# A change to a kernel

A Trainium2 kernel in raw Bass. Each change is traced through the code before it is run; then its result is given, and at the end why.

## The inputs

From the reference program:

~~~python
D_MODEL = 1024
BATCH = 1
SEQ = 256
DEPTH = 2
ATTN_HEADS = 8
ATTN_HEAD_DIM = 64
ATTN_WIDTH = ATTN_HEADS * ATTN_HEAD_DIM
IDX_HEADS = 4
IDX_HEAD_DIM = 64
MAX_TOPK = 256
Q_BLOCK = 128
HGRN_HEADS = 4
HGRN_KEY_DIM = 128
HGRN_VAL_DIM = 128
HGRN_F_WIDTH = HGRN_HEADS * HGRN_KEY_DIM
HGRN_WIDTH = HGRN_HEADS * HGRN_VAL_DIM
HGRN_CHUNK = 64
D_FF = -(-8 * D_MODEL // (3 * 256)) * 256
ROPE_THETA = 10000.0
EPS = 1e-6
IN_WIDTHS = (ATTN_WIDTH, ATTN_WIDTH, ATTN_WIDTH,
             IDX_HEADS * IDX_HEAD_DIM, IDX_HEAD_DIM, IDX_HEADS,
             HGRN_F_WIDTH, HGRN_F_WIDTH, HGRN_WIDTH, HGRN_WIDTH,
             D_MODEL, D_MODEL)
D_IN = sum(IN_WIDTHS)
DEPTH_2 = 1
D_MIX = D_MODEL
ATTN_WIDTH_2 = D_MIX // 2
HEAD_DIM = 64
N_HEADS = ATTN_WIDTH_2 // HEAD_DIM
CONV_WIDTH = D_MIX - ATTN_WIDTH_2
CONV_GROUPS = CONV_WIDTH // HEAD_DIM
CONV_K = 31
D_IN_2 = 3 * ATTN_WIDTH_2 + N_HEADS + 2 * CONV_WIDTH
D_FF_2 = int(math.ceil((8 * D_MODEL / 3) / 256) * 256)
def setup_inputs(seed=0):
    out = dict(first_inputs(seed))
    for name, value in second_inputs(seed + 1).items():
        if name != "x":
            out[name + "_2"] = value
    return out
def setup_inputs(seed=0):
    import zlib
    import numpy as np
    out = dict(_drawn_inputs(seed))
    spreads = {}
    factors = {'norm_mix': 4.07,
     'norm_ffn': 4.4,
     'q_norm': 8.0,
     'k_norm': 8.0,
     'hgrn_norm': 8.0,
     'hgrn_lower_bound': 6.234,
     'conv_b_2': 64.0,
     'conv_ln_g_2': 37.312,
     'conv_ln_b_2': 200.0,
     'mix_pre_g_2': 13.019,
     'mix_post_g_2': 34.224,
     'ffn_pre_g_2': 27.312,
     'ffn_post_g_2': 36.6,
     'ada_b_2': 4.0}
    for name, (base, spread) in spreads.items():
        noise = np.random.default_rng([zlib.crc32(name.encode()), seed]).standard_normal(out[name].shape)
        drawn = base * np.exp(spread * noise) if base else spread * noise
        out[name] = __import__('jax').numpy.asarray(drawn.astype(out[name].dtype))
    for name, factor in factors.items():
        out[name] = (out[name] * factor).astype(out[name].dtype)
    return out
~~~

## The kernel

This version passes the check below. Parts that the changes do not touch are left out, as marked.

~~~python
import math
from contextlib import ExitStack
import numpy as np
import concourse.bass as bass
from concourse import mybir
F32 = mybir.dt.float32
F32R = mybir.dt.float32r
I32 = mybir.dt.int32
U8 = mybir.dt.uint8
ALU = mybir.AluOpType
ACT = mybir.ActivationFunctionType
AX = mybir.AxisListType.X
P = 128
D = 1024
T = 256
NT = T // P
KC = D // P
DH = 64
H = 8
IH = 4
TOPK = 64
RH = 4
CH = 64
# ... lines 24 to 29 stand in the diff
TAKEN = -3e38
LEVELS = (1, 2, 4, 8, 16, 32, 64)
LEVEL_BANK = (2, 3, 1, 2, 3, 0, 1, 2)
RAW = 6
SPL = 3
UC = 256
COLS = {}
for _name, _n in (("norm_mix", 16), ("norm_ffn", 16), ("hgrn_norm", 2), ("lb", 8), ("mix_pre", 8), ("mix_post", 8),
                  ("ffn_pre", 8), ("ffn_post", 8), ("ada_b", 48), ("conv_b", 4), ("ln_g", 4), ("ln_b", 4),
                  ("c", 8), ("conv_w", 4 * CONV_K), ("b_f", 1)):
    COLS[_name] = (sum(n for _, n in COLS.values()), _n)
NPAR = sum(n for _, n in COLS.values())
# ... lines 42 to 47 left out
PADW = T + CONV_K - 1
# ... lines 49 to 77 left out
UNITS = plan_units()
# ... lines 79 to 109 left out
    count, bank, last, out, free_at = {"act": 0, "dve": 0, "gu": 0}, 0, {}, [], []
# ... lines 111 to 135 left out
def build(nc, a, out):
    base = (nc.sbuf_base + 31) // 32 * 32
    def at(name, shape, dt, off_kb):
        return nc.alloc_sbuf_tensor_at(name, shape, dt, offset=base + int(off_kb * 1024))[:]
# ... lines 140 to 145 left out
    hn = at("h_norm", [P, KC, T], F32, 120)
# ... lines 147 to 204 left out
    gu = at("gu", [P, 512], F32, 187)
    gu_h = [at(f"gu_hi{i}", [P, 2, T], F32R, 189 + 2 * i) for i in range(2)]
# ... lines 207 to 213 stand in the diff
    lfa = at("f_abs", [8, T], F32, 152)
    lfm = at("f_min", [8, T], F32, 153)
# ... lines 216 to 219 left out
    yg = at("y_gained", [P, 4, 512], F32, 136)
    gain_row = [at("mixer_gain_row", [P, D], F32, 159), at("ffn_gain_row", [P, D], F32, 163)]
    gain_dram = nc.dram_tensor("gain_rows_in_dram", (2, D), F32, kind="Internal").ap()
    xn = at("x_tm_normed", [P, 4, 512], F32, 167)
    top = [base + 199 * 1024]
    def small(name, shape, dt=F32):
# ... lines 226 to 228 left out
    par = small("params", [P, NPAR])
# ... lines 230 to 232 left out
    ones = small("ones", [P, P])
# ... lines 234 to 247 left out
    gain = small("gain2", [P, 4, KC])
# ... lines 249 to 257 left out
    def pc(name, i=0, n=1):
        o = COLS[name][0] + i
        return par[:, o:o + n]
    S = [nc.alloc_psum_tensor(f"stream{i}", [P, 512], F32)[:] for i in range(4)]
    A = [nc.alloc_psum_tensor(f"steps{i}", [P, 512], F32)[:] for i in range(4)]
    sem = nc.alloc_semaphore
    class Event:
        def __init__(self, name, n=1):
            self.sem, self.n, self.seen = sem(name), n, 0
        def at(self, b, i=0):
            return self.sem, b * self.n + i + 1
        def upto(self, b):
            return self.sem, (b + 1) * self.n
# ... lines 271 to 273 left out
        def step(self):
            self.count += 1
            self.last = (self.sem, self.count)
            return self.sem, 1
        def mark(self, event):
            event.seen += 1
            self.last = (event.sem, event.seen)
            return event.sem, 1
# ... lines 282 to 289 left out
    gains_in, par_in, masks_in, out_done = sem("gains_in"), sem("params_in"), sem("masks_in"), sem("out_done")
    ones_set, cact_set = Event("ones_set"), Event("cact_set")
# ... lines 292 to 298 stand in the diff
    x_new = Event("x_updated", 4)
    y_copied = Event("y2_copied", 4)
    x2_new = Event("x2_updated", 4)
    gains_out, gain_row_in = sem("gains_written_out"), [sem("mixer_gain_row_in"), sem("ffn_gain_row_in")]
    x_turned, x_set, o_sq2, o_rs2 = Event("x_turned", 4), Event("x_tm_set", 4), Event("out_squares", 4), Event("out_rstd", 2)
    x_scaled, x_sq2, x_ms2 = Event("x_tm_scaled_by_act", 2), Event("x_tm_squares"), Event("x_tm_mean_squares")
    p_part, x_rs, x_norm, h_turned = Event("out_part", 3), Event("x_tm_rstd"), Event("x_tm_normed_set", 2), Event("h_turned", 4)
    ada_hi, ada_lo = sem("ada_hi"), sem("ada_lo")
    ada_read = Event("modulation_read", len(ADA_GROUPS))
    evac["mod"] = ada_read.sem
    gains_set, ones_rounded = Event("gains_set"), Event("ones_rounded")
    sh_hi, sh_lo, v_sig, g_silu = (Event(n) for n in ("shift_hi", "shift_lo", "value_gate_set", "shifted_silu_set"))
    i_rot, i_t, iT_set = Event("index_rotated", 2), Event("index_transposed", 2), Event("index_T_set", 2)
    s_mm, s_relu, s_used, s_sel = (Event(n, k) for n, k in (
        ("score_products", 2), ("score_relu", 2), ("relu_used", 2), ("selected", 2)))
    qk_sq, qk_ss, qk_rs, qk_rot, qk_t, qkT_set = (Event(n, k) for n, k in (
        ("qk_squares", 2), ("qk_sums", 2), ("qk_rstd", 2), ("qk_rotated", 2), ("qk_transposed", 4), ("qkT_set", 4)))
    a_lg, a_mx, a_ex, a_rd, a_rt, a_ri, a_pt, a_pte, a_pv, a_y, a_hi, a_lo = (Event(n, k) for n, k in (
        ("logits", 8), ("row_max_set", 2), ("probs_set", 8), ("row_sums_inverted", 2), ("inverses_turned", 2),
        ("inverses_set", 2), ("probs_transposed", 6),
        ("probsT_set", 6), ("attended", 2), ("y_scaled", 2), ("ya_hi_set", 2), ("ya_lo_set", 2)))
    r_k, r_m, r_lv, r_o, r_sq, r_var, r_rs, r_y, r_hi, r_lo, r_free, r_copy = (
        Event(n, k) for n, k in (
            ("keys_set", 1), ("decayed", 8),
            ("pair_products", 10), ("recurrence_out", 2), ("o_squares", 2), ("o_sum", 2), ("o_rstd", 2),
            ("yh_set", 1), ("yh_hi_set", 1), ("yh_lo_set", 1), ("pairs_taken", 5), ("blocks_copied", 3)))
    k_long, k_pack = Event("keys_decayed", 6), Event("keys_packed", 7)
    flip_set = Event("reversed_ident_set")
    r_back, r_back_set = Event("values_turned_back"), Event("values_reversed")
    r_diag, m_half = Event("diagonals_taken", 2), Event("merge_half", 2)
    g_sig, g_scaled = Event("gates_set", 2), Event("gates_scaled", 3)
    f_act, q_act, hg_act = Event("forget_set", 2), Event("hgrn_q_set", 2), Event("hgrn_gate_set", 2)
    g_mix, g_hi, g_lo = Event("mixed", 4), Event("mixed_hi", 4), Event("mixed_lo", 4)
# ... lines 332 to 338 stand in the diff
        Event(n, k) for n, k in (
            ("f_parts", 1), ("cum_set", 1), ("conv_folded", 1), ("conv_sum", 1), ("conv_mean", 1),
# ... lines 341 to 345 left out
        return next(m for m, u in enumerate(UNITS) if u[1] == b and u[2] == name and u[0] in ("tm", "tw", "fm"))
# ... lines 347 to 349 left out
        return 2048 if UNITS[m][0] in ("down", "merge", "tout") else (4 if UNITS[m][0] == "tw" else KC) * ncols(m)
    def bank(m, i=0):
# ... lines 352 to 358 stand in the diff
    sum_x, rest_x, rs_x = den[:, 0, 4:8], den[:, 1, 2:4], mx[:, 0, 0:2]
    def logit_bank(B, h):
# ... lines 361 to 371 left out
    def load_ada(sp, i):
        b, j = i // ADA_LAYER, i % ADA_LAYER
        if j == 0:
            sp.wait_ge(unit_done, UOUT[b])
            sp.wait_ge(*g_lo.at(b, 3))
        if i >= 2:
            sp.wait_ge(ada_summed, i - 1)
        sp.dma_start(ada_raw[i % 2].rearrange("p (k n) -> p k n", n=UC), block_cols(a["ada_w_2"], 0, UC * i, UC))\
            .then_inc(ada_landed[i % 2], 16)
    def load(sp, m):
        slot, done = raw[m % RAW], landed[m % RAW]
        if m >= RAW:
            sp.wait_ge(*lo_at(m - RAW))
        kind, b, name, c, w = UNITS[m]
        if kind == "merge":
            half = slot.rearrange("p (k n) -> p k n", n=UC)
            sp.dma_start(half[:, 0:4, :], block_cols(a["w_proj_attn"], b, c, w)).then_inc(done, 16)
            sp.dma_start(half[:, 4:8, :], block_cols(a["w_proj_hgrn"], b, c, w)).then_inc(done, 16)
        elif kind in ("down", "tout"):
            src = a["w_ffn_out"][b] if b < 2 else a["w_ffn_out_2"][0] if kind == "down" else a["w_o_2"][0]
            sp.dma_start(slot.rearrange("p (k n) -> p k n", n=D),
                         src.rearrange("(k p) n -> p k n", p=P)[:, 2 * name:2 * name + 2, :]).then_inc(done, 16)
        else:
            src = {"tm": "w_in", "tw": "w_in", "fm": "w_in", "out": "w_out", "gate": "w_ffn_in", "up": "w_ffn_in"}[kind]
            if b == 2:
                src = {"w_in": "w_in_2", "w_out": "w_o_2", "w_ffn_in": "w_ffn_in_2"}[src]
            ks = slice(0, KC) if kind != "tw" else slice(0, 4) if first_half(UNITS[m]) else slice(4, 8)
            sp.dma_start(slot[:, 0:held(m)].rearrange("p (k n) -> p k n", n=w),
                         block_cols(a[src], 0 if b == 2 else b, c, w)[:, ks, :]).then_inc(done, 16)
# ... lines 401 to 403 left out
    def _(sp):
# ... lines 405 to 408 left out
        sp.dma_start(con, a["consts"]).then_inc(par_in, 16)
        sp.dma_start(posi, a["positions"]).then_inc(par_in, 16)
        sp.dma_start(gqk.rearrange("p l i d -> p (l i d)"), a["gqk"]).then_inc(par_in, 16)
        for m in range(2, len(UNITS)):
            load(sp, m)
            if m == 4:
                sp.dma_start(mskf, a["masks"]).then_inc(masks_in, 16)
            if m in ADA_AFTER:
                load_ada(sp, ADA_AFTER[m])
# ... lines 418 to 424 stand in the diff
                for i in range(2):
                    sp.dma_start(gain_row[i], gain_dram[i:i + 1, :].broadcast_to([P, D]))\
                        .then_inc(gain_row_in[i], 16)
        for j in range(4):
            sp.wait_ge(*x2_new.at(1, j))
            sp.dma_start(out[P * (j // 2):P * (j // 2) + P, 512 * (j % 2):512 * (j % 2) + 512], x_tm[:, j, :])\
                .then_inc(out_done, 16)
        sp.wait_ge(out_done, 64)
    @block.tensor
    def _(pe):
# ... lines 435 to 469 left out
        def stream(count, before=None, between=None):
            for _ in range(count):
                m = cur[0]
                cur[0] += 1
                kind, b, name, _, _ = UNITS[m]
# ... lines 475 to 561 left out
        def modulation(b, g):
# ... lines 563 to 567 left out
            for n, j in enumerate(ADA_GROUPS[g]):
                pe.wait_ge(ada_lo, ADA_LAYER * b + j + 1)
                dst = S[3][:, UC * n:UC * n + UC]
# ... lines 571 to 580 stand in the diff
                mm = pe.matmul(A[0][:, 0:T], ones, hn[:, k, :], start=k == 0, stop=k == KC - 1)
            if j == 3:
                mm.then_inc(n_ms.sem, 1)
        def normed(ni, pairs=range(4)):
            return {2 * j: [n_lo.at(NTH_NORM[ni], j)] for j in pairs}
        def gained(ni, pairs=range(4)):
            return {2 * j: [x_lo.at(ni, j)] for j in pairs}
        def transposes(dst_banks, src, ev, chunks):
# ... lines 589 to 594 left out
        def attend(b, qt, free):
# ... lines 596 to 600 left out
            for n, h in enumerate(HEAD_ORDER):
# ... lines 602 to 604 left out
                o = DH * (h % 2)
                dst = logit_bank(B, h)[:, 0:n_s]
                if b == 2:
                    mm = pe.matmul(dst, qa[0:DH + H, h, qs], ka[0:DH + H, h, 0:n_s], start=True, stop=True)
                else:
                    mm = pe.matmul(dst, qT[o:o + DH, h // 2, qs], kT[o:o + DH, h // 2, 0:n_s], start=True, stop=True)
                if n % 2:
                    mm.then_inc(a_lg.sem, 1)
            yield
            n_t = 0
            for h in range(H):
                if h % 2 == 0:
# ... lines 617 to 649 left out
            yield
        def last_chunk():
# ... lines 652 to 663 stand in the diff
            for c in range(4):
                mm = pe.transpose(A[j][:, P * c:P * c + P], xT[:, 4 * (j % 2) + c, P * (j // 2):P * (j // 2) + P],
# ... lines 666 to 676 left out
        def high_parts_first():
# ... lines 678 to 684 left out
            for j in range(4):
                pairs = [(n, k) for n in range(2) for k in (2 * j, 2 * j + 1)]
# ... lines 687 to 733 left out
        def mixer(b):
            ni = 2 * b
# ... lines 736 to 741 left out
            pe.wait_ge(*n_rs.at(ni))
# ... lines 743 to 780 left out
            second = attend(b, 1, [a_y.at(b, 0)])
# ... lines 782 to 857 left out
        second = attend(2, 1, [a_pte.at(2, 1)])
        taps = last_chunk()
# ... lines 860 to 862 left out
        next(first)
        stream(1)
# ... lines 865 to 871 stand in the diff
        next(taps)
        next(second)
        pe.wait_ge(*c_fold.at(0))
        mm = pe.matmul(conv_bank[:, T:2 * T], ones, hn2[:, 0, :], start=True, stop=True)
        mm.then_inc(c_ms.sem, 1)
        next(second)
        next(second)
        stream(1)
        pe.wait_ge(*c_fold2.at(0))
        mm = pe.matmul(conv_bank[:, 0:T], ones, scr[:, 0, :], start=True, stop=True)
# ... lines 882 to 885 left out
    def _(act):
        lane = Lane("act_lane")
        cur = [0]
        act.dma_start(par, a["params"]).then_inc(gains_in, 16)
# ... lines 890 to 892 left out
        def f(out_, in_, func, **kw):
            return act.activation(out_, in_, func, **kw)
# ... lines 895 to 902 left out
        def step():
            cur[0] += 1
# ... lines 905 to 919 left out
        def rstd(dst, src, n, ev_in, ev_out, load=True):
# ... lines 921 to 923 left out
            f(dst, src, ACT.Ln, scale=1.0 / n, bias=eps[0:dst.shape[0], :]).then_inc(*lane.step())
# ... lines 925 to 928 left out
        def shifted_in(dst, m, func, event):
            act.wait_ge(*evacuated(m))
            for c in range(2):
                ins = f(dst[:, c, :], dst[:, c, :], func, bias=sbias[:, 0, c:c + 1])
                ins.then_inc(*(lane.mark(event) if c else lane.step()))
        def gained_hi(ni, g, j):
            dst = hh if ni in (0, 2) else xg_h if ni < 4 else xs_h[:, :, 0:T]
            for k in (2 * j, 2 * j + 1):
                ins = f(dst[:, k, :], xT[:, k, :], ACT.Copy, scale=g(k))
                ins.then_inc(*(lane.mark(x_hi) if k % 2 else lane.step()))
        def square(ni, j):
            f(hn[:, 2 * j:2 * j + 2, :], xT[:, 2 * j:2 * j + 2, :], ACT.Square).then_inc(*lane.mark(n_sq))
        def normed_hi(ni):
            for j in range(4):
                act.wait_ge(*n_hn.at(NTH_NORM[ni], j))
                if ni < 4:
                    f(hh[:, 2 * j:2 * j + 2, :], hn[:, 2 * j:2 * j + 2, :], ACT.Copy).then_inc(*lane.mark(n_hi))
                else:
                    for k in (2 * j, 2 * j + 1):
                        ins = f(hh[:, k, :], hn[:, k, :], ACT.Identity, bias=mod[:, 3 * (ni - 4), k:k + 1])
                        ins.then_inc(*(lane.mark(n_hi) if k % 2 else lane.step()))
# ... lines 950 to 952 left out
        def row_factor(dst, sums, rest, t, event):
            act.wait_ge(*lane.last)
            f(rest[:, t:t + 1], sums[:, 2 * t:2 * t + 1], ACT.Identity, scale=1.0 / D, bias=eps).then_inc(*lane.step())
# ... lines 956 to 969 left out
        def mixer_out():
# ... lines 971 to 986 left out
            for j in range(4):
                if j == 2:
                    act.wait_ge(*h_turned.at(0, 2))
                    for k in (4, 5):
                        f(hn2[:, k, :], A[2][:, T * (k % 2):T * (k % 2) + T], ACT.Identity, scale=gain[:, 1, k:k + 1],
                          bias=mod[:, 3, k:k + 1]).then_inc(*lane.step())
# ... lines 993 to 1002 left out
        def attend(b, qt):
# ... lines 1004 to 1006 left out
            for h in range(H):
                scale = qsc[:, H * qt + h:H * qt + h + 1] if b < 2 else SCALE
                ins = f(pr[:, h, 0:n_s], pr[:, h, 0:n_s], ACT.Exp, scale=scale, bias=mx[:, qt, h:h + 1],
# ... lines 1010 to 1070 left out
        def wide_evac(dst, c=0):
            for t in range(NT):
                how = dict(scale=rs_t[:, t:t + 1]) if scaled_after(UNITS[here()]) else {}
                ins = f(dst[:, t, :], bank(here(), t)[:, c:c + dst.shape[2]], ACT.Copy, **how)
                ins.then_inc(*(emptied() if t == NT - 1 else lane.step()))
        def mixer(b, x_ready):
# ... lines 1077 to 1126 left out
            for qt in range(NT):
# ... lines 1128 to 1131 left out
                for i in range(2):
                    src = (A[2 + i] if qt == 0 else A[i]).rearrange("p (c t) -> p c t", c=2)
                    ins = f(rel.rearrange("p (c i) t -> p i c t", i=2)[:, i, :, 0:n_s], src[:, :, 0:n_s], ACT.Relu,
# ... lines 1135 to 1160 left out
            first, second = attend(b, 0), attend(b, 1)
# ... lines 1162 to 1186 left out
            def pack(i):
                h = 2 ** i
                for t in range(NT):
                    src, dst = (x.rearrange("p c (n two h) -> p c n two h", two=2, h=h)[:, :, :, t, :] for x in (hk[:, t], kp[i % 2]))
                    ins = f(dst, src, ACT.Copy)
# ... lines 1192 to 1240 left out
            for i in range(2):
                act.wait_ge(*r_var.at(b, i))
                f(halves[i], A[i], ACT.Ln, scale=1.0 / P, bias=eps).then_inc(*lane.step())
# ... lines 1244 to 1273 left out
        for j in range(4):
            act.wait_ge(*x_new.at(1, j))
            gained_hi(4, lambda k: gain[:, 0, k:k + 1], j)
            if j:
                square(4, j - 1)
        square(4, 3)
# ... lines 1280 to 1289 stand in the diff
        tick(2)
        act.preload_act_table_set("natural_log_exp_and_others")
        unit_in()
        z = bank(here())[0:8, 0:T]
        bf = pc("b_f")[0:8, :]
        f(lfa, z, ACT.Abs, bias=bf).then_inc(*lane.step())
# ... lines 1296 to 1298 left out
        f(lfa, lfa, ACT.Ln, bias=1.0).then_inc(*lane.mark(c_f))
# ... lines 1300 to 1305 left out
        f(qa[DH:DH + H], ident[DH:DH + H, DH:DH + H].unsqueeze(2).broadcast_to([H, H, T]), ACT.Copy).then_inc(*lane.step())
        act.wait_ge(*c_cum.at(0))
        f(ka[DH:DH + H], lfa.unsqueeze(1).broadcast_to([H, H, T]), ACT.Copy, scale=-1.0 / SCALE).then_inc(*lane.mark(c_rows))
        act.wait_ge(*n_lo.upto(NTH_NORM[4]))
        for i, dst in enumerate((qa, ka)):
            for j in range(2):
                step()
                unit_in()
                for n in range(2):
                    ins = f(dst[0:DH, 4 * j + n:4 * j + 4:2, :], b2(here())[DH * n:DH * n + DH], ACT.Copy)
                    ins.then_inc(*(emptied() if n else lane.step()))
# ... lines 1317 to 1324 left out
        first, second = attend(2, 0), attend(2, 1)
        next(first)
        for j in range(2):
            step()
            unit_in()
            f(v[:, :, UC * j:UC * j + UC], b2(here()), ACT.Copy).then_inc(*emptied())
# ... lines 1331 to 1350 stand in the diff
            f(cv[:, c, :], cv[:, c, :], ACT.Silu, bias=pc("ln_b", c)).then_inc(*lane.mark(c_act))
            act.wait_ge(*lane.last)
            f(yc_h[:, c, :], cv[:, c, :], ACT.Copy).then_inc(*lane.mark(c_hi))
# ... lines 1354 to 1361 left out
    def _(dve):
        lane = Lane("dve_lane")
        cur = [0]
        tt, ts_, stt = dve.tensor_tensor, dve.tensor_scalar, dve.scalar_tensor_tensor
# ... lines 1366 to 1375 left out
        def step():
            cur[0] += 1
# ... lines 1378 to 1380 left out
        def tick(n=1):
            for _ in range(n):
# ... lines 1383 to 1386 left out
        def unit_in(m=None):
            dve.wait_ge(unit_done, (here() if m is None else m) + 1)
# ... lines 1389 to 1397 stand in the diff
               xs_h[:, :, T:T + 2].bitcast(F32), ALU.subtract).then_inc(*lane.mark(sh_lo))
        def shifted_evac(dst, i, done):
# ... lines 1400 to 1402 left out
            for c in range(2):
                ins = dve.tensor_copy(sbias[:, i, c:c + 1], bank(here(), c)[:, T:T + 1])
                ins.then_inc(*(emptied() if c and done else lane.step()))
        def gained_lo(ni, g, j):
            hi, lo = (hh, hl) if ni in (0, 2) else (xg_h, xg_l) if ni < 4 else (xs_h[:, :, 0:T], xs_l[:, :, 0:T])
            dve.wait_ge(*x_hi.at(ni, j))
# ... lines 1409 to 1417 stand in the diff
                .then_inc(*emptied())
        def normalise(ni, g, shift=None):
            def low(j):
                dve.wait_ge(*n_hi.at(NTH_NORM[ni], j))
                if shift:
                    for k in (2 * j, 2 * j + 1):
                        ins = stt(hl[:, k, :], hn[:, k, :], shift(k), hh[:, k, :].bitcast(F32), ALU.add, ALU.subtract)
                        ins.then_inc(*(lane.mark(n_lo) if k % 2 else lane.step()))
# ... lines 1426 to 1428 left out
            dve.wait_ge(*n_rs.at(ni))
            for k in range(KC):
                ins = stt(hn[:, k, :], xT[:, k, :], g(k), rs, ALU.mult, ALU.mult)
                ins.then_inc(*(lane.mark(n_hn) if k % 2 else lane.step()))
# ... lines 1433 to 1443 left out
        def modulation(b, g):
# ... lines 1445 to 1452 left out
            tt(cols, cols, pc("ada_b", first, n), ALU.add).then_inc(*lane.mark(ada_read))
        def gains(b):
            dve.wait_ge(*lane.last)
            if b == 0:
                ts_(gain[:, 0, :], mod[:, 1, :], 1.0, None, ALU.add).then_inc(*lane.step())
                dve.wait_ge(*lane.last)
                tt(gain[:, 0, :], gain[:, 0, :], pc("mix_pre", 0, 8), ALU.mult).then_inc(*lane.mark(gains_set))
                return
            ts_(gain[:, 1, :], mod[:, 4, :], 1.0, None, ALU.add).then_inc(*lane.step())
            tt(gain[:, 2, :], mod[:, 2, :], pc("mix_post", 0, 8), ALU.mult).then_inc(*lane.step())
            tt(gain[:, 3, :], mod[:, 5, :], pc("ffn_post", 0, 8), ALU.mult).then_inc(*lane.step())
            dve.wait_ge(*lane.last)
            tt(gain[:, 1, :], gain[:, 1, :], pc("ffn_pre", 0, 8), ALU.mult).then_inc(*lane.mark(gains_set))
# ... lines 1466 to 1475 left out
        def qk(b, i, x):
            dve.wait_ge(*qk_sq.at(b, i))
            dve.tensor_reduce(qss[:, i, :], qsq.rearrange("p t (h d) -> p (t h) d", h=H), AX, ALU.add).then_inc(*lane.mark(qk_ss))
# ... lines 1479 to 1484 left out
            ts_(qsc, qsc, SCALE, None, ALU.mult).then_inc(*lane.step())
# ... lines 1486 to 1488 left out
            tt(x3, x3, qss[:, i, :].unsqueeze(2).broadcast_to([P, NT * H, DH]), ALU.mult).then_inc(*lane.mark(qk_rot))
        def select(b, qt):
# ... lines 1491 to 1494 left out
            for h in range(IH):
                w = iwh[:, qt, h:h + 1]
                if h == 0:
                    ts_(sc, rel[:, h, 0:n_s], w, None, ALU.mult).then_inc(*lane.step())
                else:
                    dve.wait_ge(*lane.last)
                    ins = stt(sc, rel[:, h, 0:n_s], w, sc, ALU.mult, ALU.add)
                    ins.then_inc(*lane.mark(s_used)) if h == IH - 1 else ins.then_inc(*lane.step())
            dve.wait_ge(*lane.last)
            stt(sc, seen, -NEG, sc, ALU.add, ALU.add).then_inc(*lane.step())
# ... lines 1505 to 1514 left out
            ts_(sel[:, qt, 0:n_s], sc, TAKEN, None, ALU.is_equal).then_inc(*lane.step())
            dve.wait_ge(*lane.last)
            stt(sel[:, qt, 0:n_s], sel[:, qt, 0:n_s], -NEG, seen, ALU.mult, ALU.add).then_inc(*lane.mark(s_sel))
            yield
        def attend(b, qt, bias):
            n_s = P * (qt + 1)
            B = A
            if qt:
                dve.wait_ge(*a_pt.at(b, 1))
            for n, h in enumerate(HEAD_ORDER):
                if (b, qt, n) == (2, 1, 4):
                    yield
                if n % 2 == 0:
                    dve.wait_ge(*a_lg.at(b, 4 * qt + n // 2))
                dve.tensor_tensor_reduce(pr[:, h, 0:n_s], logit_bank(B, h)[:, 0:n_s], bias,
                                            1.0, TAKEN, ALU.add, ALU.max, mx[:, qt, h:h + 1]).then_inc(*lane.step())
            dve.wait_ge(*lane.last)
            if b < 2:
                stt(mx[:, qt, :], mx[:, qt, :], -1.0, qsc[:, H * qt:H * qt + H], ALU.mult, ALU.mult).then_inc(*lane.mark(a_mx))
            else:
                ts_(mx[:, qt, :], mx[:, qt, :], -SCALE, None, ALU.mult).then_inc(*lane.mark(a_mx))
# ... lines 1536 to 1539 left out
            dve.tensor_copy(yT[:, qt].rearrange("p c (h d) -> p (c h) d", h=2), den[:, qt, :].unsqueeze(2).broadcast_to([P, H, DH]))\
# ... lines 1541 to 1566 left out
        def longer_blocks(i):
            first, second = halves(blk[i], 1)
            tt(blk[i + 1].unsqueeze(3), first, second, ALU.mult).then_inc(*lane.step())
# ... lines 1570 to 1590 left out
        def sum_ada(i):
# ... lines 1592 to 1594 left out
            ts_(acc, w[:, 0, :], cact[:, 0:1], None, ALU.mult).then_inc(*lane.step())
            for k in range(1, KC):
                dve.wait_ge(*lane.last)
                ins = stt(acc, w[:, k, :], cact[:, k:k + 1], acc, ALU.mult, ALU.add)
                ins.then_inc(*(lane.step() if k < KC - 1 else (ada_summed, 1)))
# ... lines 1600 to 1642 left out
        def mixer(b):
# ... lines 1644 to 1685 left out
            first, second = attend(b, 0, sel[:, 0, 0:P]), attend(b, 1, sel[:, 1, :])
# ... lines 1687 to 1730 left out
            tt(flip, ident[:, ::-1], ones, ALU.mult).then_inc(*lane.mark(flip_set))
# ... lines 1732 to 1790 left out
            for j in range(4):
                step()
                unit_in()
                x = xT[:, 2 * j:2 * j + 2, :].rearrange("p c t -> p (c t)")
                tt(x, bank(here()), x, ALU.add).then_inc(*emptied())
# ... lines 1796 to 1802 stand in the diff
                shift_lo(0)
            next_gain = (lambda k: gain[:, 0, k:k + 1]) if b else (lambda k: pc("norm_mix", 8 + k))
# ... lines 1805 to 1816 left out
        def setup_lb():
# ... lines 1818 to 1836 left out
            ts_(oml, lbs, -1.0, 1.0, ALU.mult, ALU.add).then_inc(*lane.mark(lb_set))
        def setup_rope():
            two_pi, parts = 2 * math.pi, []
# ... lines 1840 to 1849 left out
            for t in range(NT):
                ts_(ang[:, t, :], inv, posf[:, t:t + 1], None, ALU.mult).then_inc(*lane.step())
            for i, (dst, turn, add) in enumerate(((sinT[:, :, 32:64], 0.0, 0.0), (cosT[:, :, 0:32], 0.25, math.pi / 2))):
                k, r = rope_w[:, 1 + 2 * i], rope_w[:, 2 + 2 * i]
                dve.wait_ge(*lane.last)
                ts_(k, ang, 1 / two_pi, turn, ALU.mult, ALU.add).then_inc(*lane.step())
                dve.wait_ge(*lane.last)
                ts_(k, k, magic, magic, ALU.add, ALU.subtract).then_inc(*lane.step())
                src = ang
                for p_ in parts:
                    dve.wait_ge(*lane.last)
                    stt(r, k, -p_, src, ALU.mult, ALU.add).then_inc(*lane.step())
                    src = r
                dve.wait_ge(*lane.last)
                ts_(r, r, add, math.pi * (1 - 1e-7), ALU.add, ALU.min).then_inc(*lane.step())
                dve.wait_ge(*lane.last)
                ins = ts_(dst, r, -math.pi * (1 - 1e-7), None, ALU.max)
                ins.then_inc(*lane.mark(rope_arg)) if i else ins.then_inc(*lane.step())
        def setup_tables():
            dve.wait_ge(*rope_trig.at(0))
            dve.tensor_copy(cosT[:, :, 32:64], cosT[:, :, 0:32]).then_inc(*lane.step())
            ts_(sinT[:, :, 0:32], sinT[:, :, 32:64], -1.0, None, ALU.mult).then_inc(*lane.step())
            dve.wait_ge(*lane.last)
        dve.memset(ones, 1.0).then_inc(*lane.mark(ones_set))
# ... lines 1874 to 1882 left out
        dve.memset(upad[:, :, 0:CONV_K - 1], 0.0).then_inc(*lane.step())
        ts_(vis, vis, -NEG, None, ALU.add).then_inc(*lane.step())
        def conv(taps, chunks):
            for j in taps:
                for c in chunks:
                    o = COLS["conv_w"][0] + CONV_K * c + j
                    w, src = par[:, o:o + 1], upad[:, c, j:j + T]
                    if j == 0:
                        ts_(cv[:, c, :], src, w, pc("conv_b", c), ALU.mult, ALU.add).then_inc(*lane.step())
                    else:
# ... lines 1893 to 1898 stand in the diff
        dve.wait_ge(*v_sig.at(0))
        for c in range(2):
            ins = stt(upad[:, c, CONV_K - 1:PADW], cv[:, 2 + c, :], sbias[:, 1, c:c + 1], sgate[:, c, :], ALU.add, ALU.mult)
            ins.then_inc(*(lane.mark(v_set) if c else lane.step()))
        dve.wait_ge(*lane.last)
        conv(range(0, 1), (0, 1))
        split_ahead()
        conv(range(1, 7), (0, 1))
# ... lines 1907 to 1910 left out
        ts_(lfm, bank(m)[0:8, 0:T], pc("b_f")[0:8, :], 0.0, ALU.add, ALU.min).then_inc(*emptied())
# ... lines 1912 to 1914 left out
        for t in range(NT):
            s = slice(P * t, P * t + P)
            dve.tensor_tensor_scan(lfa[:, s], ones[0:8, :], lfm[:, s], lfa[:, P * t - 1:P * t] if t else 0.0,
                                      ALU.mult, ALU.add).then_inc(*(lane.mark(c_cum) if t else lane.step()))
            dve.wait_ge(*lane.last)
        conv(range(7, 10), (0, 1))
        tick()
        conv(range(10, 16), (0, 1))
        tick()
        unit_in()
# ... lines 1925 to 1966 stand in the diff
        tt(scr[:, 0, :], scr[:, 0, :], scr[:, 1, :], ALU.add).then_inc(*lane.mark(c_fold2))
        split_ahead()
        dve.wait_ge(*c_rs.at(0))
        for c in range(4):
            stt(cv[:, c, :], cv[:, c, :], pc("ln_g", c), rs, ALU.mult, ALU.mult).then_inc(*lane.mark(c_aff))
        for c in range(4):
            dve.wait_ge(*c_hi.at(0, c))
            tt(yc_l[:, c, :], cv[:, c, :], yc_h[:, c, :].bitcast(F32), ALU.subtract).then_inc(*lane.mark(c_lo))
# ... lines 1975 to 1982 stand in the diff
            dve.wait_ge(*gained)
            stt(x_tm[:, j, :], yg[:, j, :], rs_t[:, j // 2:j // 2 + 1], x_tm[:, j, :], ALU.mult, ALU.add)\
# ... lines 1985 to 1988 left out
        parts = [gained_out(0, 0), gained_out(0, 1)]
# ... lines 1990 to 1997 left out
        for j in range(2):
            ts_(xn[:, j, :], x_tm[:, j, :], rs_x[:, 0:1], None, ALU.mult).then_inc(*lane.mark(x_norm))
        def affine(j):
            dve.wait_ge(*h_turned.at(0, j))
            for k in (2 * j, 2 * j + 1):
                ins = ts_(hn2[:, k, :], A[j][:, T * (k % 2):T * (k % 2) + T], gain[:, 1, k:k + 1], mod[:, 3, k:k + 1],
                          ALU.mult, ALU.add)
                ins.then_inc(*(lane.mark(n_hn) if k % 2 else lane.step()))
# ... lines 2006 to 2019 left out
        parts = [gained_out(1, j) for j in range(3)]
# ... lines 2021 to 2025 left out
def _params(i):
    def cols(x):
        return np.ascontiguousarray(x).reshape(-1, P).T
    conv = np.concatenate([np.ascontiguousarray(i["conv_w_2"][0]).T.reshape(4, P, CONV_K)[c] for c in range(4)], axis=1)
    b_f = np.zeros((P, 1), np.float32)
    b_f[0:H, 0] = i["b_f_2"][0]
    parts = [cols(i[n]) for n in ("norm_mix", "norm_ffn", "hgrn_norm", "hgrn_lower_bound", "mix_pre_g_2",
# ... lines 2033 to 2074 left out
~~~

## The check

Each version is built for the chip and then run in the instruction-level simulator with its race detector on. The run must end, and the outputs must be finite and agree with the reference within bounds. A version can fail by a data race, a semaphore race, a deadlock, NaN or inf, wrong values, a read of memory that it has not written, or a refusal by the build. The simulator fills memory that was never written with NaN and refuses most reads of bytes that still belong to an earlier tile.

## Change 1, to the kernel above

~~~diff
--- before.py
+++ after.py
@@ -24,6 +24,7 @@
 FF = 2816
 FS = FF // 256
 CONV_K = 31
+PE_TAPS = 24
 SCALE = DH ** -0.5
 EPS = 1e-6
 NEG = -1e30
@@ -207,7 +208,7 @@
     gu_l = [at(f"gu_lo{i}", [P, 2, T], F32R, 193 + 2 * i) for i in range(2)]
     upad = at("conv_in", [P, 4, PADW], F32, 183)
     cv = at("conv_acc", [P, 4, T], F32, 188)
-    diag = [at(f"conv_diagonal{j}", [P, P], F32, (194, 155, 148, 124)[j // 8] + 0.5 * (j % 8)) for j in range(CONV_K)]
+    diag = [at(f"conv_diagonal{j}", [P, P], F32, (194, 155, 148, 124)[j // 8] + 0.5 * (j % 8)) for j in range(PE_TAPS)]
     yc_h = at("conv_out_hi", [P, 4, T], F32R, 148)
     yc_l = at("conv_out_lo", [P, 4, T], F32R, 155)
     sgate = at("conv_gate", [P, 2, T], F32, 192)
@@ -292,7 +293,7 @@
     rope_arg, rope_trig, lb_exp, lb_set, lb_max = (Event(n) for n in ("rope_arg", "rope_trig", "lb_exp", "lb_set", "lb_max"))
     n_sq, n_ms, n_rs, n_hn, n_hi, n_lo = (Event(n, k) for n, k in (
         ("norm_squares", 4), ("norm_sum", 1), ("norm_rstd", 1), ("norm_out", 4), ("norm_hi", 4), ("norm_lo", 4)))
-    n_fold, p_fold = Event("norm_squares_folded", 4), Event("post_squares_folded", 4)
+    n_fold = Event("norm_squares_folded")
     p_sq, p_ms, p_rs = Event("post_squares", 4), Event("post_sum"), Event("post_rstd")
     x_hi, x_lo, n_rt, rt_set = Event("x_gained_hi", 4), Event("x_gained_lo", 4), Event("rstd_turned"), Event("rstd_of_token_set")
     sg_silu, d_part = Event("gate_silu_set", 2), Event("down_part", 3)
@@ -332,7 +333,7 @@
     y_pv, y_y, y_hi, y_lo = (Event("second_" + n, 2) for n in ("attended", "y_scaled", "ya_hi_set", "ya_lo_set"))
     f_gu, f_hi, f_lo = Event("gu_set", FS), Event("gu_hi_set", FS), Event("gu_lo_set", FS)
     evac["gu"] = f_gu.sem
-    c_diag, c_tap, c_pe = Event("diagonals_set", 4), Event("last_chunk_summed"), Event("last_chunk_set")
+    c_diag, c_tap = Event("diagonals_set", 3), Event("last_chunk_summed")
     c_fold2 = Event("conv_squares_folded")
     c_rows, v_set = Event("cum_rows_set"), Event("values_set")
     c_f, c_cum, c_fold, c_ms, c_mu, c_cen, c_sq, c_var, c_rs, c_aff, c_act, c_hi, c_lo = (
@@ -352,7 +353,7 @@
         return S[BANKS[m][0][i]]
     def evacuated(m):
         return evac[evac_engine(UNITS[m])], BANKS[m][2]
-    HEAD_ORDER = (0, 2, 1, 3, 4, 6, 5, 7)
+    HEAD_ORDER = range(H)
     conv_bank = bank(UOUT[2] + 3)
     turn_bank = [bank(UOUT[2] + j) for j in range(3)]
     half_bank = [A[0], turn_bank[0]]
@@ -418,7 +419,8 @@
             if m == U0[2] + 8:
                 sp.wait_ge(*gains_set.at(1))
                 for i in range(2):
-                    sp.dma_start(gain_dram[i].rearrange("(p c) -> p c", p=P), gain[:, 2 + i, :]).then_inc(gains_out, 16)
+                    sp.dma_start(gain_dram[i].rearrange("(c p) -> p c", p=P), gain[:, 2 + i, :],
+                                 allow_slow_non_contiguous=True).then_inc(gains_out, 16)
             if m == UOUT[2] + 7:
                 sp.wait_ge(gains_out, 32)
                 sp.wait_ge(*a_pt.upto(2))
@@ -571,10 +573,9 @@
                 pe.matmul(dst, ones_r, ada_h[:, j % 4, :], start=True, stop=False)
                 pe.matmul(dst, ones_r, ada_l[:, j % 4, :], start=False, stop=True).then_inc(ada_done, 1)
         def norm_sum(ni):
-            for j in range(4):
-                pe.wait_ge(*n_fold.at(ni, j))
-                mm = pe.matmul(A[0][:, 0:T], ones, hn[:, 2 * j, :], start=j == 0, stop=j == 3)
-            mm.then_inc(n_ms.sem, 1)
+            pe.wait_ge(*n_fold.at(ni))
+            pe.matmul(A[0][:, 0:T], ones, hn[:, 0, :], start=True, stop=False)
+            pe.matmul(A[0][:, 0:T], ones, hn[:, 1, :], start=False, stop=True).then_inc(n_ms.sem, 1)
         def square_sum(ni, j):
             pe.wait_ge(*n_sq.at(ni, j))
             for k in (2 * j, 2 * j + 1):
@@ -652,12 +653,12 @@
             for e, c in BANKS[UOUT[2] + 3][1]:
                 pe.wait_ge(evac[e], c)
             pe.wait_ge(*evacuated(unit(2, "val1")))
-            for j in range(CONV_K):
+            for j in range(PE_TAPS):
                 if j % 8 == 0:
                     if j:
                         yield
                     pe.wait_ge(*c_diag.at(0, j // 8))
-                mm = pe.matmul(conv_bank[:, 0:T], diag[j], upad[:, 3, j:j + T], start=j == 0, stop=j == CONV_K - 1)
+                mm = pe.matmul(conv_bank[:, 0:T], diag[j], upad[:, 3, j:j + T], start=j == 0, stop=j == PE_TAPS - 1)
             mm.then_inc(c_tap.sem, 1)
             yield
         def turn_x(j):
@@ -865,7 +866,6 @@
         next(second)
         pe.wait_ge(*evacuated(unit(2, "v1")))
         next(first)
-        next(taps)
         next(taps)
         next(second)
         next(taps)
@@ -1280,10 +1280,10 @@
         split_ahead()
         rstd(rs, A[0][:, 0:T], D, n_ms.at(4), n_rs)
         def diagonals(n):
-            for j in range(8 * n, min(8 * n + 8, CONV_K)):
+            for j in range(8 * n, 8 * n + 8):
                 o = COLS["conv_w"][0] + CONV_K * 3 + j
                 ins = f(diag[j], ident, ACT.Copy, scale=par[:, o:o + 1])
-                ins.then_inc(*(lane.mark(c_diag) if j in (7, 15, 23, CONV_K - 1) else lane.step()))
+                ins.then_inc(*(lane.mark(c_diag) if j % 8 == 7 else lane.step()))
         tick()
         normed_hi(4)
         shifted_in(sgate, here(), ACT.Sigmoid, v_sig)
@@ -1331,20 +1331,17 @@
             if j == 0:
                 next(first)
                 next(first)
-                diagonals(3)
             split_ahead()
         next(first)
         next(second)
-        act.wait_ge(*c_tap.at(0))
-        f(cv[:, 3, :], conv_bank[:, 0:T], ACT.Identity, bias=pc("conv_b", 3)).then_inc(*lane.mark(c_pe))
         next(second)
         act.wait_ge(*gains_set.at(1))
         act.wait_ge(*c_ms.at(0))
         f(rs, conv_bank[:, T:2 * T], ACT.Copy, scale=1.0 / 512).then_inc(*lane.mark(c_mu))
         next(second)
+        next(second)
         act.wait_ge(*c_cen.at(0))
         f(scr, cv, ACT.Square).then_inc(*lane.mark(c_sq))
-        next(second)
         rstd(rs, conv_bank[:, 0:T], 512, c_var.at(0), c_rs)
         for c in range(4):
             act.wait_ge(*c_aff.at(0, c))
@@ -1389,9 +1386,6 @@
         def emptied():
             lane.last = (evac["dve"], BANKS[here()][2])
             return evac["dve"], 1
-        def fold(j, squares, done):
-            dve.wait_ge(*squares)
-            tt(hn[:, 2 * j, :], hn[:, 2 * j, :], hn[:, 2 * j + 1, :], ALU.add).then_inc(*lane.mark(done))
         def shift_lo(i):
             dve.wait_ge(*sh_hi.at(i))
             tt(xs_l[:, :, T:T + 2], mod[:, 3 * i, :].unsqueeze(2).broadcast_to([P, KC, 2]),
@@ -1409,9 +1403,13 @@
             for k in (2 * j, 2 * j + 1):
                 ins = stt(lo[:, k, :], xT[:, k, :], g(k), hi[:, k, :].bitcast(F32), ALU.mult, ALU.subtract)
                 ins.then_inc(*(lane.mark(x_lo) if k % 2 else lane.step()))
-        def squares_folded(ni, pairs=range(4)):
-            for j in pairs:
-                fold(j, n_sq.at(ni, j), n_fold)
+        def squares_folded(ni, parts=range(2)):
+            for i in parts:
+                dve.wait_ge(*n_sq.at(ni, 2 * i + 1))
+                tt(hn[:, 4 * i:4 * i + 2, :], hn[:, 4 * i:4 * i + 2, :], hn[:, 4 * i + 2:4 * i + 4, :], ALU.add).then_inc(*lane.step())
+            if 1 in parts:
+                dve.wait_ge(*lane.last)
+                tt(hn[:, 0:2, :], hn[:, 0:2, :], hn[:, 4:6, :], ALU.add).then_inc(*lane.mark(n_fold))
         def scaled_evac(dst, by=rs):
             unit_in()
             tt(dst, bank(here()).rearrange("p (c t) -> p c t", c=2), by.unsqueeze(1).broadcast_to([P, 2, T]), ALU.mult)\
@@ -1796,7 +1794,7 @@
                 gained_lo(2 * b + 1, lambda k: pc("norm_ffn", 8 * b + k), j)
                 if j < 3:
                     split_ahead()
-                squares_folded(2 * b + 1, range(j - 1, j + j // 3) if j else ())
+                squares_folded(2 * b + 1, (j - 2,) if j >= 2 else ())
             split_ahead()
             feed_forward(b)
             if b:
@@ -1893,6 +1891,24 @@
                         dve.wait_ge(lane.sem, lane.count + 1 - len(chunks))
                         ins = stt(cv[:, c, :], src, w, cv[:, c, :], ALU.mult, ALU.add)
                         ins.then_inc(*lane.step())
+        tap_done = {}
+        def tap(c, j):
+            o = COLS["conv_w"][0] + CONV_K * c + j
+            w, src = par[:, o:o + 1], upad[:, c, j:j + T]
+            if c in tap_done:
+                dve.wait_ge(*tap_done[c])
+            if j == (PE_TAPS if c == 3 else 0):
+                ts_(cv[:, c, :], src, w, pc("conv_b", c), ALU.mult, ALU.add).then_inc(*lane.step())
+            else:
+                stt(cv[:, c, :], src, w, cv[:, c, :], ALU.mult, ALU.add).then_inc(*lane.step())
+            tap_done[c] = lane.last
+        def taps_in_turn(pairs):
+            for n in pairs:
+                tap(2, n)
+                if n < 24:
+                    tap(n % 2, 19 + n // 2)
+                else:
+                    tap(3, n)
         step()
         shifted_evac(cv[:, 2:4, :], 1, True)
         dve.wait_ge(*lane.last)
@@ -1925,42 +1941,45 @@
         dve.wait_ge(*evacuated(here() - 1))
         tt(upad[:, 2:4, CONV_K - 1:PADW], bank(here()).rearrange("p (c t) -> p c t", c=2), sgate, ALU.mult)\
             .then_inc(*emptied())
-        conv(range(16, 20), (0, 1))
+        conv(range(16, 19), (0, 1))
+        dve.wait_ge(*lane.last)
+        taps_in_turn(range(0, 1))
         tick()
-        conv(range(20, 24), (0, 1))
+        taps_in_turn(range(1, 5))
         tick()
-        conv(range(24, 28), (0, 1))
+        taps_in_turn(range(5, 9))
         tick()
         first, second = (attend(2, qt, vis[:, T - P * (qt + 1):T]) for qt in range(NT))
         next(first)
-        conv(range(28, CONV_K), (0, 1))
-        conv(range(0, 4), (2,))
+        taps_in_turn(range(9, 14))
         next(first)
-        conv(range(4, 18), (2,))
+        taps_in_turn(range(14, 22))
         next(second)
         next(first)
-        conv(range(18, 22), (2,))
+        taps_in_turn(range(22, 24))
         next(first)
-        conv(range(22, 26), (2,))
+        taps_in_turn(range(24, 27))
         next(second)
-        conv(range(26, CONV_K), (2,))
+        taps_in_turn(range(27, CONV_K))
         step()
         split_ahead()
         dve.wait_ge(*lane.last)
         tt(hn2[:, 0, :], cv[:, 0, :], cv[:, 1, :], ALU.add).then_inc(*lane.step())
         dve.wait_ge(*lane.last)
         tt(hn2[:, 0, :], hn2[:, 0, :], cv[:, 2, :], ALU.add).then_inc(*lane.step())
+        dve.wait_ge(*c_tap.at(0))
+        tt(cv[:, 3, :], conv_bank[:, 0:T], cv[:, 3, :], ALU.add).then_inc(*lane.step())
         dve.wait_ge(*lane.last)
-        dve.wait_ge(*c_pe.at(0))
         tt(hn2[:, 0, :], hn2[:, 0, :], cv[:, 3, :], ALU.add).then_inc(*lane.mark(c_fold))
         next(second)
         step()
         split_ahead()
         step()
+        next(second)
+        next(second)
         dve.wait_ge(*c_mu.at(0))
         tt(cv, cv, rs.unsqueeze(1).broadcast_to([P, 4, T]), ALU.subtract).then_inc(*lane.mark(c_cen))
-        for _ in range(3):
-            next(second)
+        next(second)
         dve.wait_ge(*c_sq.at(0))
         tt(scr[:, 0:2, :], scr[:, 0:2, :], scr[:, 2:4, :], ALU.add).then_inc(*lane.step())
         dve.wait_ge(*lane.last)
@@ -1975,8 +1994,7 @@
         def gained_out(i, j):
             dve.wait_ge(gain_row_in[i], 16)
             dve.wait_ge(*o_sq2.at(i, j))
-            row = gain_row[i].rearrange("p (q c) -> p c q", c=KC)[:, 4 * (j % 2):4 * (j % 2) + 4, :]
-            tt(yg[:, j, :].rearrange("p (c q) -> p c q", c=4), A[j].rearrange("p (c q) -> p c q", c=4), row, ALU.mult).then_inc(*lane.step())
+            tt(yg[:, j, :], A[j], gain_row[i][:, 512 * (j % 2):512 * (j % 2) + 512], ALU.mult).then_inc(*lane.step())
             return lane.last
         def finished(i, j, gained):
             dve.wait_ge(*o_rs2.at(i, j // 2))
~~~

### Trace

1. Hunks in order.
- `PE_TAPS = 24`; `diag` shrinks from 31 to 24 tiles.
- `n_fold` becomes one mark per norm; `p_fold` goes.
- `c_diag` has 3 marks; `c_pe` goes.
- `HEAD_ORDER` goes from (0,2,1,3,4,6,5,7) to `range(H)`.
- The gain DMA writes DRAM as `"(c p) -> p c"`.
- `norm_sum` uses two matmuls.
- The tap loop is 24 long, with one `next(taps)` removed.
- ACT: `diagonals` loses its fourth group and the `c_pe` block, and one `next(second)` moves ahead of `c_cen`.
- DVE: `fold` goes, `squares_folded` is rewritten, and `tap`/`taps_in_turn` are added with a new schedule.
- DVE adds the PSUM part of chunk 3 itself, and two `next(second)` move before `c_mu`.
- `gained_out` reads the gain row directly.

2. Diagonals. j=0..7 lie at 194 to 198 KB, 8..15 at 155 to 159, 16..23 at 148 to 152. The fourth area at 124 is unused, and indices 24 to 30 have no remaining printed user. `j % 8 == 7` marks at 7, 15 and 23, giving counts 1, 2, 3. PE waits `c_diag.at(0, j // 8)` at j=0, 8, 16, which asks for 1, 2, 3. The calls for groups 0 to 2 are in lines left out; only `diagonals(3)` was removed.

3. Generator `taps`. It yields at j=8, at j=16 and at the end: three. Old lines 868, 869, 871 and 872 made four `next(taps)` calls for the four old yields; three remain. `mm` at j=23 has `stop=True` and increments `c_tap`, so the count matches and no StopIteration appears.

4. Norm folding. Do all eight squares reach the sum? Part 0 waits `n_sq.at(ni, 1)` and makes hn0+hn2, hn1+hn3. Part 1 waits pair 3 and makes hn4+hn6, hn5+hn7. After `dve.wait_ge(*lane.last)`, hn0 and hn1 absorb hn4 and hn5. Part 0 incremented the same lane earlier, so the count waited for contains its step as well. PE sums hn0 and hn1, and `n_fold.at(ni)` is count ni+1, against 4·ni+j+1 before. In the mixer loop j=2 gives part 0 and j=3 part 1; the old j=3 trip also waited for pair 3, so no earlier demand is placed on ACT. `normalise` overwrites hn only after `n_rs`, which follows `n_ms` on the second matmul. The sum is complete.

5. Tap coverage. Chunks 0 and 1: `conv` does 0..15, then 16..18. `taps_in_turn` with n=0 does `tap(0, 19)`, n=1 `tap(1, 19)`, n=12 `tap(0, 25)`, n=23 `tap(1, 30)`. Chunk 2 gets n=0..30 over ranges 0, 1-4, 5-8, 9-13, 14-21, 22-23, 24-26, 27-30, with no gap. Chunk 3 gets 24..30 on DVE and 0..23 on PE. Is the bias added once? Chunk 3 starts at `j == PE_TAPS`, where `ts_` adds `pc("conv_b", 3)`; the PE part adds none. Correct.

6. Dependencies among taps. Could `tap(0, 19)` read a stale `cv[:, 0]`? `dve.wait_ge(*lane.last)` stands after `conv(range(16, 19))`. Afterwards `tap_done[c]` holds the previous step of that chunk, captured directly after its increment, so a later `emptied()` cannot replace it. `tap(2, 0)` reads `upad[:, 2]`, written by the multiply that increments the evacuation semaphore. Six DVE conv instructions follow that write and the last is waited for; DVE is a strict FIFO, so the write is behind a completed later instruction. `cv[:, 2:4]` was last read by the stt making upad chunks 0 and 1, earlier on DVE.

7. The PSUM part of chunk 3. `dve.wait_ge(*c_tap.at(0))` precedes the add, whose single PSUM operand is `conv_bank[:, 0:T]`, legal for VectorE. The last `tap(3, 30)` is covered by the `lane.last` waits before it. The add is waited for before `c_fold`. PE's next write to `conv_bank`, columns T:2T, waits `c_fold`, so no bank conflict with this read. The matmul to columns 0:T waits `c_fold2`, later still. `yc_h` at 148 and `yc_l` at 155 overlay diagonals, but both follow `c_aff` or `c_hi`, hence `c_rs`, `c_fold` and `c_tap`. ACT's lost direct wait is replaced by that chain.

8. Deadlock around the mean. DVE: `c_fold`, stage 3, stages 4 and 5, wait `c_mu`, `c_cen`, stage 6, wait `c_sq`. ACT: wait `c_ms`, `c_mu`, two stages, wait `c_cen`, square. PE: wait `c_fold`, `c_ms`, two stages, `stream(1)`, wait `c_fold2`. ACT can reach `c_mu` and its third and fourth stages while DVE runs 4 and 5. A cycle needs ACT's fourth stage to want DVE's sixth. The stage bodies (lines 1010 on, and 1536 on) are left out. Totals stay six for DVE and four for ACT. No cycle is visible, though it is not fully closed.

9. Gain rows. Does the DRAM row match? `gain[p, 2+i, c]` belongs to feature 128c+p, and `(c p)` stores it there. `broadcast_to([P, D])` gives natural order; tile j has features 512(j%2) onwards, the slice used. The old reader undid a p·8+c layout, so both ends changed together. The load still waits `gains_out` at 32. The 4-byte runs are slow only: 1024 elements are far below 65,535 per engine.

10. Head order. PE marks `a_lg` after n=1, 3, 5, 7, and DVE waits `n // 2` over the same order, so each head's product is complete before it is read. The open point is the bank. If `logit_bank` maps by head number, with heads 0 and 2 in one bank, then after the first mark (heads 0, 1) DVE reads head 0 while PE writes head 2 into the same bank: a `PSUM_COLLISION` case in the Trainium skill. If the bank follows the position in `HEAD_ORDER`, pair (0,1) shares one, and DVE starts only when both are in. In that case heads 0 and 1 come from row tiles at partitions 0 and 64 for b<2, which the Trainium skill's PSUM page warns about for two TensorE writes. The body of `logit_bank` is left out, so neither reading is settled.

11. Removed names. `fold`, `p_fold` and `c_pe` have no printed user left; ACT reads chunk 3 only through `c_cen`, which follows DVE's write.

12. Weighing. Folding, taps, events and gain layout all close. The riskiest new access is DVE's read of `conv_bank`, closed by `c_tap` and `c_fold`. The remaining risk is the head order against unseen bank placement, where a PSUM conflict would be met first in block 0's attention; second is the moved attention stages. On the printed lines the forecast is a pass, held with moderate confidence.

Verdict before the run: it passes the check (chance of passing: 66 in 100).

### Result

The version failed with a data race.

~~~text
PsumBankConflict: PSUM bank conflict (core 0): DVE READ(steps0) and the earlier PE WRITE(steps0) both use PSUM bank 4, partitions 0-31, and nothing orders them: the earlier instruction is PE instruction #325 and engine DVE is only synchronized with PE instructions through #324.
Prior Instruction I-990 :  PE Matmult out=[dt.float32@steps0_set+256:[[512, 128], [1, 128]]] in=[dt.float32@kT_84_set+256:[[1024, 64], [1, 128]], dt.float32@qT_83_set+256:[[1024, 64], [1, 128]]] start_tensor_calc=True stop_tensor_calc=True tile_size=(64, 128) tile_position=(0, 0) 
Current Instruction I-11189 : DVE TENSOR_TENSOR_REDUCE_ADD_MAX wait:S[logits]>=1 out=[dt.float32@probs_98_set:[[2048, 128], [1, 128]], dt.float32@row_max_189_set:[[16, 128], [1, 1]]] in=[dt.float32@steps0_set:[[512, 128], [1, 128]], dt.float32@sel_bias_96_set:[[512, 128], [1, 128]], -300000000000000000000000000000000000000, 1] isa_opcode=174 verify=True op_name=TENSOR_TENSOR_REDUCE_ADD_MAX rd1_en=True subdim=0 shape=CustomDveShape.TTSS imm2=0.0 row=1 perf_max=0 stateful=False 
~~~

## Trying a fix

Step 10's first reading holds. PE instruction #325 writes `steps0` at +256 with the kT and qT slices of head 2, while DVE, synchronized through #324 by `logits` >= 1, reads head 0. `HEAD_ORDER = range(H)` split that pair; a repair must mark 0 and 2 together.

~~~diff
--- before.py
+++ after.py
@@ -354,5 +354,5 @@
     def evacuated(m):
         return evac[evac_engine(UNITS[m])], BANKS[m][2]
-    HEAD_ORDER = range(H)
+    HEAD_ORDER = (0, 2, 1, 3, 4, 6, 5, 7)
     conv_bank = bank(UOUT[2] + 3)
     turn_bank = [bank(UOUT[2] + j) for j in range(3)]
~~~

With the old order PE writes heads 0 and 2 before the first `a_lg` mark, so the DVE read at count 1 follows both writes to `steps0`; the other pairs follow the same pattern. Mark counts and space stay the same. The folding, taps and gain rows stay as changed. The remaining risk is a fault in the last block that the early stop hid, most likely among the moved attention stages, so a pass is likely but not certain. Chance of passing: 83 in 100.

The patched version passed the check.

The run confirms that `HEAD_ORDER` was the faulty line and that the rest passes beside it; no hunk was tested alone, and the patched version was not run on a chip. The patch cures the fault and gives up only the head order. "a repair must mark 0 and 2 together" is too strong: a read that waited for a mark after head 2 would serve. "the other pairs follow the same pattern" guesses at the left-out `logit_bank`.

## Why change 1 failed

The deciding rule is in the Trainium skill's PSUM page: a TensorE write and a VectorE read in one bank and quadrant must not overlap, even at different columns. Before the change, the order placed both heads of the shared bank before the first mark, and that protected the read. The skill page gives error 1004 and wrong read data, so a chip is exposed to harm whenever the two overlap; not run there.

The trace in hindsight. Step 10 reached the place and stated the very failure. It then left this open because the body of `logit_bank` was "left out, so neither reading is settled", and step 12 forecast a pass.

The printed code narrows the choice. `B = A` gives four banks of 512 fp32 columns, and eight heads of up to 256 columns fill them two to a bank. If heads 0 and 1 shared a bank, `o = DH * (h % 2)` would, for `b` below 2, put their writes on different row tiles, which the skill's PSUM page warns against. If head 0 shared with any head after head 1, the first mark would come too early. Both placements named in step 10 were hazardous, so its doubt pointed to a failure, not to a pass. The old order, grouping heads of equal parity per mark, was a further sign.

The message refutes the alternative placement. The wait cycle left open in step 8 did not appear in the run of the patched version, which keeps that schedule.

To carry over. When the order of matmuls changes under a mark that counts them, list which heads each mark now covers and which PSUM bank each uses. When a reader is released, every TensorE write to the same bank and quadrant must be either complete or itself held until that read is done; if every placement considered is hazardous, an unseen placement function does not support a pass.
